# A change to a kernel

A Trainium2 kernel in Tile for eight cores. Each change is traced through the code before it is run; then its result is given, and at the end why.

## The inputs

From the reference program:

~~~python
D_MODEL = 2048
BATCH = 1
SEQ = 256
DEPTH = 1
GRID_W = 64
HEAD_DIM = 128
NA_HEADS = 4
NA_WIN_R = 8
NA_WIN_C = 16
DA_HEADS = 4
DA_QK_DIM = 64
DA_V_DIM = 2 * DA_QK_DIM
DA_BLOCK = 128
GDN_HEADS = 8
GDN_DK = 128
GDN_DV = 128
GDN_CONV = 5
GDN_CHUNK = 64
N_BRANCHES = 3
FFN_HIDDEN = (((8 * D_MODEL + 2) // 3 + 255) // 256) * 256
RMS_EPS = 1e-6
NA_W = NA_HEADS * HEAD_DIM
DA_QK_W = DA_HEADS * 2 * DA_QK_DIM
DA_V_W = DA_HEADS * DA_V_DIM
GDN_K_W = GDN_HEADS * GDN_DK
GDN_V_W = GDN_HEADS * GDN_DV
GDN_CONV_CH = 2 * GDN_K_W + GDN_V_W
IN_SIZES = (NA_W, NA_W, NA_W, DA_QK_W, DA_QK_W, DA_V_W, GDN_K_W, GDN_K_W, GDN_V_W, GDN_V_W, 2 * GDN_HEADS, 2 * GDN_HEADS)
IN_WIDTH = sum(IN_SIZES)
kernel_name = "hybrid_natten_diffattn_gdn_block"
~~~

The reference program's inputs, by name, type and shape, before any split over the cores:

~~~text
x: bfloat16 [1, 256, 2048]
c: bfloat16 [1, 2048]
ada_w: bfloat16 [1, 2048, 12288]
ada_b: bfloat16 [1, 12288]
norm1_g: bfloat16 [1, 2048]
norm2_g: bfloat16 [1, 2048]
w_in: bfloat16 [1, 2048, 7200]
gate_w: bfloat16 [1, 2048, 6144]
gate_b: bfloat16 [1, 6144]
na_qnorm_g: bfloat16 [1, 128]
na_knorm_g: bfloat16 [1, 128]
na_rpb: bfloat16 [1, 4, 15, 31]
da_qnorm_g: bfloat16 [1, 64]
da_knorm_g: bfloat16 [1, 64]
da_lambda: bfloat16 [1, 4, 64]
da_subln_g: bfloat16 [1, 128]
gdn_conv_w: bfloat16 [1, 5, 3072]
gdn_a_log: bfloat16 [1, 2, 8]
gdn_dt_bias: bfloat16 [1, 2, 8]
gdn_norm_g: bfloat16 [1, 128]
w_branch_a: bfloat16 [1, 512, 2048]
w_branch_b: bfloat16 [1, 512, 2048]
w_branch_c: bfloat16 [1, 1024, 2048]
w_out: bfloat16 [1, 2048, 2048]
ffn_w1: bfloat16 [1, 2048, 5632]
ffn_w3: bfloat16 [1, 2048, 5632]
ffn_w2: bfloat16 [1, 5632, 2048]
~~~

## The kernel

This version passes the check below.

~~~python
import math
import numpy as np
import ml_dtypes
from concourse import bass, mybir
BF = mybir.dt.bfloat16
F32 = mybir.dt.float32
A = mybir.AluOpType
F = mybir.ActivationFunctionType
RG = [list(range(8))]
ALL = ("core_a", "core_b", "hbm")
EPS = 1e-6
def input_shard_spec():
    return {k: (None, None, ALL) for k in ("w_branch_a", "w_branch_b", "w_branch_c", "w_out", "ffn_w1", "ffn_w3", "ffn_w2")}
def _consts():
    bf = ml_dtypes.bfloat16
    p = np.arange(128)
    i = np.arange(256)
    ident = np.eye(128)
    tf = [(p[:, None] + 128 * c <= i[None]).astype(float) for c in range(2)]
    tb = [(p[:, None] + 128 * c >= i[None]).astype(float) for c in range(2)]
    lf = []
    for l in range(7):
        b = 1 << l
        r, c = p[:, None], p[None]
        lf.append(((r // (2 * b) == c // (2 * b)) & ((r // b) % 2 == 1) & ((c // b) % 2 == 0)).astype(float))
    lb = [m.T for m in lf]
    flip = np.kron(np.eye(2), np.eye(64)[::-1])
    cst = np.concatenate(tf + tb + lf + lb + [flip], axis=1).astype(bf)
    typ = np.zeros((8, 128, 8), np.float32)
    mty = np.zeros((8, 128, 128), np.float32)
    amask = np.zeros((8, 128, 2, 256), np.float32)
    for r in range(8):
        na = r < 4
        typ[r, :, 0] = na
        typ[r, :, 1] = not na
        if na:
            typ[r, :, 2] = 128 ** -0.5
            typ[r, :, 4] = 1.0
            mty[r] = 1.0 / 128
        else:
            typ[r, :64, 2] = 0.125
            typ[r, 64:, 3] = 0.125
            typ[r, :, 5] = 0.8
            mty[r, :64, :64] = 1.0 / 64
            mty[r, 64:, 64:] = 1.0 / 64
        for t in range(2):
            q = t * 128 + p
            if na:
                qc, kc = q % 64, i % 64
                st = np.clip(qc - 8, 0, 48)
                ok = (kc[None] >= st[:, None]) & (kc[None] < st[:, None] + 16)
                amask[r, :, t] = np.where(ok, 0.0, -1e9)
            else:
                amask[r, :, t] = -(2.0 ** (-2.0 * (r - 3))) * np.abs(q[:, None] - i[None])
    return ident.astype(bf), cst, typ, mty.astype(bf), amask.reshape(8, 128, 512).astype(bf)
class Fill:
    def __init__(self):
        self.q = []
        self.sec = None
        self.need = 0
    def step_sec(self):
        try:
            self.need = next(self.sec)
        except StopIteration:
            self.sec = None
    def one(self):
        while self.q:
            try:
                next(self.q[0])
                break
            except StopIteration:
                self.q.pop(0)
        if self.sec is not None:
            self.need -= 1
            if self.need <= 0:
                self.step_sec()
    def fill(self, n):
        for _ in range(n):
            self.one()
    def run(self, gen):
        for n in gen:
            self.fill(n)
    def drain(self):
        while self.q or self.sec is not None:
            self.one()
def kernel(tc, ins, outs):
    nc = tc.nc
    idn_n, cst_n, typ_n, mty_n, amask_n = _consts()
    cons = dict(idn=nc.inline_tensor(idn_n, name="c_idn"), cst=nc.inline_tensor(cst_n, name="c_cst"),
                typ=nc.inline_tensor(typ_n, name="c_typ"), mty=nc.inline_tensor(mty_n, name="c_mty"),
                amask=nc.inline_tensor(amask_n, name="c_amask"))
    pids = (nc.sync.partition_id(), nc.scalar.partition_id(), nc.gpsimd.partition_id(), nc.vector.partition_id())
    with tc.sbuf_pool(name="keep", bufs=1) as K, tc.sbuf_pool(name="wts", bufs=1) as W, \
            tc.psum_pool(name="ps", bufs=8) as P:
        g = {}
        def kt(name, shape, dt=BF):
            g[name] = K.tile(shape, dt, name=name)
            return g[name]
        hT = kt("hT", [128, 16, 256])
        kt("modS", [128, 4], F32)
        kt("modG", [128, 8, 4], F32)
        kt("w4s", [128, 2, 32])
        kt("w4", [128, 8, 2, 32])
        kt("yaS", [128, 256])
        kt("yaG", [128, 8, 256])
        kt("ycS", [128, 256])
        kt("ycG", [128, 8, 256])
        g["mgS"] = [K.tile([128, 256], BF, name=f"mgS{c}") for c in range(2)]
        g["mgG"] = [K.tile([128, 8, 256], BF, name=f"mgG{c}") for c in range(2)]
        g["x2S"] = [K.tile([128, 257], BF, name=f"x2S{c}") for c in range(2)]
        g["x2G"] = [K.tile([128, 8, 257], BF, name=f"x2G{c}") for c in range(2)]
        kt("ssS", [1, 256], F32)
        kt("ssG", [8, 256], F32)
        g["gS"] = [K.tile([128, 256], BF, name=f"gS{j}") for j in range(6)]
        g["fS"] = [K.tile([128, 256], BF, name=f"fS{t}") for t in range(2)]
        hv = [hT[:, 8 * c:8 * c + 8, :] for c in range(2)]
        g["gG"] = [t[:] for t in g["mgG"]] + [g["yaG"][:], g["ycG"][:]] + hv
        g["fG"] = [t[:].rearrange("p r c -> p (r c)")[:, 0:2048].rearrange("p (r c) -> p r c", r=8) for t in g["x2G"]]
        shared = [t[:] for t in [g["modG"], g["w4"], g["yaG"], g["ycG"]] + g["mgG"] + g["x2G"] + [g["ssG"], hT]]
        with tc.collective(replica_groups=RG, shared_outs=shared, sems=17) as cc:
            sems = list(cc.sems)
            def gather(dst, src, pat="R p c -> S p R c"):
                s = sems.pop(0)
                inc = cc.remote_dma_broadcast_einops(dst, src, remote_sem=s, repeat=pat)
                cc.wait_inc(s, inc, acquire=[dst])
            E_ = mybir.EngineType
            with tc.manual_schedule(engines={E_.PE, E_.Activation, E_.SP, E_.Pool}):
                _body(tc, ins, outs, nc, K, W, P, gather, pids, cons, g)
def _body(tc, ins, outs, nc, K, W, P, gather, pids, cons, g):
    V, S, G, T, SP = nc.vector, nc.scalar, nc.gpsimd, nc.tensor, nc.sync
    pid, pida, pidg, pidv = pids
    hT = g["hT"]
    kt_view = lambda ap: ap.rearrange("(k p) c -> p k c", p=128)
    ds = lambda r, mul, base, n: bass.ds(r * mul + base, n)
    X = mybir.AxisListType.X
    def ps(shape, dt=F32):
        return P.tile(shape, dt, name="ps", tag="ps")
    def w8(name):
        return W.tile([128, 4608], BF, name=name, tag="w8", bufs=6)
    def wtile():
        return W.tile([128, 2816], BF, name="win", tag="win", bufs=8)
    idn = K.tile([128, 128], BF, name="idn")
    ident = idn[:]
    cst = K.tile([128, 1024 + 15 * 128], BF, name="cst")
    TF = [cst[:, 0:256], cst[:, 256:512]]
    TB = [cst[:, 512:768], cst[:, 768:1024]]
    LM = [[cst[:, 1024 + (d * 7 + l) * 128: 1024 + (d * 7 + l + 1) * 128] for l in range(7)] for d in range(2)]
    flip = cst[:, 1024 + 14 * 128:]
    vc = K.tile([16, 128], BF, name="vc")
    va = K.tile([32, 128], BF, name="va")
    vb = K.tile([8, 128], BF, name="vb")
    v2 = K.tile([16, 256], BF, name="v2")
    typ = K.tile([128, 8], F32, name="typ")
    mty = K.tile([128, 128], BF, name="mty")
    amask = K.tile([128, 2, 256], BF, name="amask")
    rpbt = K.tile([128, 2, 4, 64], BF, name="rpbt")
    lamt = K.tile([128, 2, 2, 64], BF, name="lamt")
    alog = K.tile([128, 2], BF, name="alog")
    dtb = K.tile([128, 2], BF, name="dtb")
    xo = K.tile([128, 2, 256], BF, name="xo")
    epsT = K.tile([128, 1], F32, name="epsT")
    V.memset(epsT[:], EPS)
    for t_ in (va, vb, v2):
        V.memset(t_[:], 0.0)
    S.dma_start(out=vc[:], in_=ins["c"][0].rearrange("(a b) -> a b", a=16))
    S.dma_start(out=ident, in_=cons["idn"][:, :])
    S.dma_start(out=v2[0:6, :], in_=ins["ada_b"][0].rearrange("(s c) -> s c", s=6)[:, ds(pida, 256, 0, 256)])
    S.dma_start(out=va[0:16, :], in_=ins["norm1_g"][0].rearrange("(a b) -> a b", a=16))
    S.preload_act_table_set("natural_log_exp_and_others")
    win = ins["w_in"][0]
    w4s, w4 = g["w4s"], g["w4"]
    G.dma_start(out=w4s[:], in_=win[ds(pidg, 256, 0, 256), 7168:7200].rearrange("(k p) c -> p k c", p=128))
    for s_ in range(3):
        G.dma_start(out=va[16 + 5 * s_:21 + 5 * s_, :], in_=ins["gdn_conv_w"][0][:, ds(pidg, 128, 1024 * s_, 128)])
    G.dma_start(out=alog[:], in_=ins["gdn_a_log"][0][:, ds(pidg, 1, 0, 1)].rearrange("a b -> (a b)").partition_broadcast(128))
    G.dma_start(out=dtb[:], in_=ins["gdn_dt_bias"][0][:, ds(pidg, 1, 0, 1)].rearrange("a b -> (a b)").partition_broadcast(128))
    G.dma_start(out=v2[6:9, :], in_=ins["gate_b"][0].rearrange("(s c) -> s c", s=3)[:, ds(pidg, 256, 0, 256)])
    G.dma_start(out=v2[9:10, :], in_=ins["norm2_g"][0:1, ds(pidg, 256, 0, 256)])
    gather(w4[:], w4s[:], "R p k c -> S p R k c")
    def late_smalls():
        G.dma_start(out=typ[:], in_=cons["typ"][ds(pidg, 1, 0, 1), :, :].rearrange("a p c -> p (a c)"))
        G.dma_start(out=lamt[:], in_=ins["da_lambda"][0].rearrange("(a b) c -> a b c", a=2).partition_broadcast(128))
        G.dma_start(out=vb[0:1, :], in_=ins["gdn_norm_g"][0:1, :])
        G.dma_start(out=vb[1:2, :], in_=ins["na_qnorm_g"][0:1, :])
        G.dma_start(out=vb[2:3, :], in_=ins["na_knorm_g"][0:1, :])
        for h_ in range(2):
            G.dma_start(out=vb[3:4, 64 * h_:64 * h_ + 64], in_=ins["da_qnorm_g"][0:1, :])
            G.dma_start(out=vb[4:5, 64 * h_:64 * h_ + 64], in_=ins["da_knorm_g"][0:1, :])
        G.dma_start(out=vb[5:6, :], in_=ins["da_subln_g"][0:1, :])
        G.dma_start(out=mty[:], in_=cons["mty"][ds(pidg, 1, 0, 1), :, :].rearrange("a p c -> p (a c)"))
        G.dma_start(out=amask[:].rearrange("p a b -> p (a b)"), in_=cons["amask"][ds(pidg, 1, 0, 1), :, :].rearrange("a p c -> p (a c)"))
        for qr in range(4):
            src = bass.AP(ins["na_rpb"], (pidg % 4) * 465 + (7 - qr) * 31 - 48, [[1, 64], [31, 4], [1, 64]])
            G.dma_start(out=rpbt[64 * (qr % 2):64 * (qr % 2) + 64, qr // 2, :, :], in_=src)
    ada = kt_view(ins["ada_w"][0])
    gk = kt_view(ins["gate_w"][0])
    wk = kt_view(win)
    P3 = ((0, 3), (3, 6), (6, 9), (9, 12), (12, 16))
    P2 = tuple((a, a + 2) for a in range(0, 16, 2))
    PM = ((0, 3), (3, 6), (6, 9), (9, 12), (12, 14), (14, 16))
    def load_cols(name, src, pieces=P3):
        t = w8(name)
        v = t[:, 0:4096].rearrange("p (k c) -> p k c", k=16)
        for a, b in pieces:
            SP.dma_start(out=v[:, a:b, :], in_=src(a, b))
        return v
    load_ada = lambda sec, pieces=P3: load_cols(f"ada{sec}", lambda a, b: ada[:, a:b, ds(pid, 256, 2048 * sec, 256)], pieces)
    load_gate = lambda br, pieces=P3: load_cols(f"gate{br}", lambda a, b: gk[:, a:b, ds(pid, 256, 2048 * br, 256)], pieces)
    def load_win(colf, pieces=P3):
        v = wtile()[:, 0:2048].rearrange("p (k c) -> p k c", k=16)
        for a, b in pieces:
            SP.dma_start(out=v[:, a:b, :], in_=wk[:, a:b, bass.ds(colf, 128)])
        return v
    xin = ins["x"][0].rearrange("(t p) c -> p t c", p=128)
    x = [wtile()[:, 0:2048] for _ in range(2)]
    for t_ in range(2):
        for a in range(0, 2048, 1024):
            SP.dma_start(out=x[t_][:, a:a + 1024], in_=xin[:, t_, a:a + 1024])
    ada_sh1 = load_ada(0)
    ada_sc1 = load_ada(1)
    acol = lambda off: pid * 128 + (pid // 4) * 1024 + off
    w_k = load_win(pid * 128 + 4096, P2)
    w_q = load_win(pid * 128 + 3072)
    def load_cst(a, b):
        SP.dma_start(out=cst[:, a:b], in_=cons["cst"][:, a:b])
    load_cst(0, 512)
    load_cst(512, 1024)
    w_v = load_win(pid * 128 + 5120)
    load_cst(1024, 1920)
    load_cst(1920, 2944)
    w_aq = load_win(acol(0))
    w_ak = load_win(acol(512))
    w_av = load_win(acol(1024))
    w_g = [load_gate(0)]
    w_z = load_win(pid * 128 + 6144)
    w_g.append(load_gate(1))
    w_g.append(load_gate(2))
    SP.dma_start(out=xo[:], in_=xin[:, :, ds(pid, 256, 0, 256)])
    t = w8("wbr")
    w_br = t[:, 0:4096].rearrange("p (k c) -> p k c", k=16)
    for wi, n, o in (("w_branch_a", 4, 0), ("w_branch_b", 4, 4), ("w_branch_c", 8, 8)):
        for h_ in range(0, n, 2):
            SP.dma_start(out=w_br[:, o + h_:o + h_ + 2, :], in_=kt_view(ins[wi][0])[:, h_:h_ + 2, :])
    ada_gt1 = load_ada(2, PM)
    w_o = load_cols("wout", lambda a, b: kt_view(ins["w_out"][0])[:, a:b, :], PM)
    ada_sc2 = load_ada(4, PM)
    w1v, w3v = kt_view(ins["ffn_w1"][0]), kt_view(ins["ffn_w3"][0])
    w13 = {}
    def load_w13(ks):
        for k in ks:
            v = wtile()[:].rearrange("p (a w c) -> p a w c", a=2, w=2)
            for a in range(2):
                SP.dma_start(out=v[:, a, 0, :], in_=w1v[:, k + 2 * a, :])
                SP.dma_start(out=v[:, a, 1, :], in_=w3v[:, k + 2 * a, :])
                w13[k + 2 * a] = v[:, a]
    load_w13((0, 4))
    ada_sh2 = load_ada(3, PM)
    load_w13((8, 12, 1, 5, 9, 13))
    ada_gt2 = load_ada(5)
    w2 = ins["ffn_w2"][0].rearrange("(r h) c -> r h c", r=8)
    w2t = []
    for s_, rs in enumerate(((0, 1, 2), (3, 4, 5), (6, 7))):
        t = w8(f"w2_{s_}")
        v = t[:].rearrange("p (k c) -> p k c", c=256)
        for n, r_ in enumerate(rs):
            for a, b in ((0, 3), (3, 5)):
                SP.dma_start(out=v[:, 5 * n + a:5 * n + b, :], in_=w2[r_, 128 * a:128 * b, :].rearrange("(j p) c -> p j c", p=128))
        SP.dma_start(out=v[0:64, 15:15 + len(rs), :], in_=w2[rs[0]:rs[0] + len(rs), 640:704, :].rearrange("r p c -> p r c"))
        w2t.append(v)
    def w2at(r_, j):
        s_, n = divmod(r_, 3)
        return w2t[s_][:, 5 * n + j, :] if j < 5 else w2t[s_][0:64, 15 + n, :]
    def sig3(dst, tmp):
        S.activation(tmp, tmp, F.Exp, scale=-1.0)
        S.activation(tmp, tmp, F.Ln, bias=1.0)
        S.activation(dst, tmp, F.Exp, scale=-1.0)
    ssx = K.tile([128, 4], F32, name="ssx")
    rsx = K.tile([128, 2], F32, name="rsx")
    junk = hT[:].rearrange("p (t k) c -> p t (k c)", t=2)
    S.activation(junk[:, 0, :], x[0], F.Square, accum_out=ssx[:, 0:1])
    V.scalar_tensor_tensor(junk[:, 1, 0:1024], x[1][:, 0:1024], 1.0, x[1][:, 0:1024], A.mult, A.mult, accum_out=ssx[:, 1:2])
    S.activation(rsx[:, 0:1], ssx[:, 0:1], F.Ln, bias=epsT[:], scale=1.0 / 2048)
    S.activation(rsx[:, 0:1], rsx[:, 0:1], F.Exp, scale=-0.5)
    S.activation(junk[:, 1, 1024:2048], x[1][:, 1024:2048], F.Square, accum_out=ssx[:, 2:3])
    V.tensor_tensor(ssx[:, 3:4], ssx[:, 1:2], ssx[:, 2:3], A.add)
    S.activation(rsx[:, 1:2], ssx[:, 3:4], F.Ln, bias=epsT[:], scale=1.0 / 2048)
    S.activation(rsx[:, 1:2], rsx[:, 1:2], F.Exp, scale=-0.5)
    dg = [K.tile([128, 128], BF, name=f"dg{t_}") for t_ in range(2)]
    for t_ in range(2):
        V.tensor_scalar(dg[t_][:], ident, rsx[:, t_:t_ + 1], None, A.mult)
    def xtrans(t_):
        for k4 in range(4):
            pt = ps([128, 4, 128])
            for j in range(4):
                T.matmul(pt[:, j, :], x[t_][:, (4 * k4 + j) * 128:(4 * k4 + j + 1) * 128], dg[t_][:], start=True, stop=True)
            (S.copy if k4 % 2 else V.tensor_copy)(hT[:, 4 * k4:4 * k4 + 4, 128 * t_:128 * t_ + 128], pt[:])
    cT = ps([128, 16], BF)
    T.transpose(cT[:], vc[:], ident[0:16, 0:16])
    cc_ = K.tile([128, 16], F32, name="cc_")
    V.tensor_scalar(cc_[:], cT[:], -40.0, None, A.max)
    csg = K.tile([128, 16], F32, name="csg")
    cx = K.tile([128, 16], F32, name="cx")
    V.tensor_copy(cx[:], cc_[:])
    xtrans(0)
    xtrans(1)
    sig3(csg[:], cx[:])
    csil = K.tile([128, 16], BF, name="csil")
    V.tensor_tensor(csil[:], csg[:], cc_[:], A.mult)
    v2T = ps([128, 2, 16], BF)
    for j in range(2):
        T.transpose(v2T[:, j, :], v2[:, 128 * j:128 * j + 128], ident[0:16, 0:16])
    vv2 = K.tile([128, 2, 16], F32, name="vv2")
    V.tensor_copy(vv2[:], v2T[:])
    vaT = ps([128, 32], BF)
    T.transpose(vaT[:], va[:], ident[0:32, 0:32])
    vva = K.tile([128, 32], F32, name="vva")
    V.tensor_copy(vva[:], vaT[:])
    def ada_cols(wts, out_ps, o0):
        for j in range(2):
            for k in range(16):
                T.matmul(out_ps[:, o0 + j:o0 + j + 1], wts[:, k, 128 * j:128 * j + 128], csil[:, k:k + 1], start=k == 0, stop=k == 15)
    modS, modG = g["modS"], g["modG"]
    mp = ps([128, 4])
    ada_cols(ada_sh1, mp, 0)
    ada_cols(ada_sc1, mp, 2)
    V.tensor_tensor(modS[:, 0:2], mp[:, 0:2], vv2[:, :, 0], A.add)
    V.tensor_tensor(modS[:, 2:4], mp[:, 2:4], vv2[:, :, 1], A.add)
    gather(modG[:], modS[:])
    late_smalls()
    g1s = K.tile([128, 8, 2], F32, name="g1s")
    V.scalar_tensor_tensor(g1s[:], modG[:, :, 2:4], 1.0, vva[:, 0:16].rearrange("p (a b) -> p a b", b=2), A.add, A.mult)
    for k in range(16):
        sc_, sh_ = g1s[:, k // 2, k % 2:k % 2 + 1], modG[:, k // 2, k % 2:k % 2 + 1]
        if k % 3 == 2:
            S.activation(hT[:, k, :], hT[:, k, :], F.Identity, bias=sh_, scale=sc_)
        else:
            V.tensor_scalar(hT[:, k, :], hT[:, k, :], sc_, sh_, A.mult, A.add)
    with tc.sbuf_pool(name="early", bufs=1) as E:
        _mix(tc, nc, E, K, ps, hT, sig3, gather, g, locals())
    with tc.sbuf_pool(name="late", bufs=1, reuse_waits="tile") as L:
        mix = L.tile([128, 16, 128], BF, name="mix")
        for k in list(range(0, 16, 2)) + list(range(1, 16, 2)):
            V.tensor_copy(mix[:, k, :].rearrange("p (w c) -> p w c", w=2), w13[k][:, :, 640:704])
        mgG, x2S, x2G, gS, gG, fS, fG = (g[n] for n in ("mgG", "x2S", "x2G", "gS", "gG", "fS", "fG"))
        mp2 = ps([128, 8])
        mod2 = K.tile([128, 4, 2], F32, name="mod2")
        pxo = ps([128, 2, 256])
        for ct in range(2):
            for t_ in range(2):
                T.matmul(pxo[:, ct, 128 * t_:128 * t_ + 128], xo[:, t_, 128 * ct:128 * ct + 128], ident, start=True, stop=True)
        xrT = L.tile([128, 2, 256], F32, name="xrT")
        S.copy(xrT[:], pxo[:])
        for n, (sec, wt) in enumerate(((2, ada_gt1), (4, ada_sc2), (3, ada_sh2))):
            ada_cols(wt, mp2, 2 * n)
            V.tensor_tensor(mod2[:, n, :], mp2[:, 2 * n:2 * n + 2], vv2[:, :, sec], A.add)
        s2g = K.tile([128, 2], F32, name="s2g")
        V.scalar_tensor_tensor(s2g[:], mod2[:, 1, :], 1.0, vv2[:, :, 9], A.add, A.mult)
        for ct in range(2):
            V.tensor_copy(x2S[ct][:, 256:257], mod2[:, 2, ct:ct + 1])
        onc = L.tile([128, 1], BF, name="onc")
        V.memset(onc[:], 1.0)
        on8 = L.tile([8, 128], F32, name="on8")
        V.memset(on8[:], 1.0 / 2048)
        x2 = L.tile([128, 2, 256], F32, name="x2")
        pss = ps([1, 256])
        pwo = [ps([128, 256]) for _ in range(2)]
        def wo(ct, kp):
            for r_ in range(8):
                T.matmul(pwo[ct][:], w_o[:, 2 * r_ + kp, 128 * ct:128 * ct + 128], mgG[kp][:, r_, :], start=kp == 0 and r_ == 0, stop=kp == 1 and r_ == 7)
        wo(0, 0)
        wo(1, 0)
        sqs = []
        for ct in range(2):
            wo(ct, 1)
            V.scalar_tensor_tensor(x2[:, ct, :], pwo[ct][:], mod2[:, 0, ct:ct + 1], xrT[:, ct, :], A.mult, A.add)
            V.tensor_scalar(x2S[ct][:, 0:256], x2[:, ct, :], s2g[:, ct:ct + 1], None, A.mult)
            gather(x2G[ct][:], x2S[ct][:])
            sq = L.tile([128, 256], BF, name=f"xsq{ct}")
            S.activation(sq[:], x2[:, ct, :], F.Square)
            sqs.append(sq)
        for ct in range(2):
            T.matmul(pss[:], onc[:], sqs[ct][:], start=ct == 0, stop=ct == 1)
        ssS, ssG = g["ssS"], g["ssG"]
        V.tensor_copy(ssS[:], pss[:])
        gather(ssG[:], ssS[:], "R p c -> S (R p) c")
        onf = L.tile([128, 128], F32, name="onf")
        V.memset(onf[:], 0.5)
        idf = L.tile([128, 128], F32, name="idf")
        V.tensor_copy(idf[:], ident)
        x2n = L.tile([128, 2, 256], F32, name="x2n")
        px = ps([128, 2, 256])
        for t_ in range(2):
            for ct in range(2):
                T.transpose(px[:, t_, 128 * ct:128 * ct + 128], x2[:, ct, 128 * t_:128 * t_ + 128], idf[:])
        S.copy(x2n[:], px[:])
        pu = {}
        rb = L.tile([128, 256], F32, name="rb")
        def rb_calc():
            prb = ps([128, 256])
            T.matmul(prb[:], on8[:], ssG[:], start=True, stop=True)
            S.activation(rb[:], prb[:], F.Ln, bias=epsT[:])
            S.activation(rb[:], rb[:], F.Exp, scale=-0.5)
            S.preload_act_table_set("exp_and_others")
        def up(u, par):
            if u not in pu:
                pu[u] = ps([128, 257])
            for r_ in range(8):
                k = 2 * r_ + par
                w = w13[k][:, u % 2, 128 * (u // 2):128 * (u // 2) + 128] if u < 10 else mix[:, k, :]
                T.matmul(pu[u][:], w, x2G[par][:, r_, :], start=par == 0 and r_ == 0, stop=par == 1 and r_ == 7)
        def glu(j):
            n = 128 if j < 5 else 64
            bh = L.tile([128, 2], F32, name="bh", bufs=2)
            b2 = L.tile([128, 1], F32, name="b2", bufs=2)
            t1 = L.tile([128, 256], F32, name="t1", bufs=2)
            t3 = L.tile([128, 256], F32, name="t3", bufs=2)
            if j < 5:
                p1, p3 = pu[2 * j][:], pu[2 * j + 1][:]
                V.tensor_tensor(t1[:], p1[:, 0:256], rb[:], A.mult)
                V.tensor_copy(bh[:, 0:1], p1[:, 256:257])
            else:
                p1 = pu[10][:]
                p3s = L.tile([64, 257], F32, name="p3s")
                S.copy(p3s[:], p1[64:128, :])
                p3 = p3s[:]
                V.tensor_tensor(t1[0:64], p1[0:64, 0:256], rb[0:64], A.mult)
                V.tensor_copy(bh[0:64, 0:1], p1[0:64, 256:257])
            V.tensor_scalar(bh[0:n, 1:2], bh[0:n, 0:1], 0.5, None, A.mult)
            th = L.tile([128, 256], F32, name="fth", bufs=2)
            S.activation(th[0:n], t1[0:n], F.Tanh, bias=bh[0:n, 1:2], scale=0.5)
            u1 = L.tile([128, 256], F32, name="fu", bufs=2)
            S.activation(u1[0:n], t1[0:n], F.Identity, bias=bh[0:n, 0:1])
            V.tensor_tensor(t3[0:n], p3[0:n, 0:256], rb[0:n], A.mult)
            V.tensor_copy(b2[0:n], p3[0:n, 256:257])
            V.scalar_tensor_tensor(u1[0:n], th[0:n], 1.0, u1[0:n], A.add, A.mult)
            V.scalar_tensor_tensor(gS[j][0:n], t3[0:n], b2[0:n], u1[0:n], A.add, A.mult)
            gather(gG[j][0:n], gS[j][0:n])
        for u in range(6):
            up(u, 0)
        for u in range(6):
            up(u, 1)
            if u == 0:
                rb_calc()
            if u % 2:
                glu(u // 2)
        for u in range(6, 11):
            up(u, 0)
            up(u, 1)
            if u == 7:
                glu(3)
            if u == 9:
                glu(4)
        glu(5)
        ada_cols(ada_gt2, mp2, 6)
        V.tensor_tensor(mod2[:, 3, :], mp2[:, 6:8], vv2[:, :, 5], A.add)
        pgt = ps([128, 256])
        for ct in range(2):
            dgt = L.tile([128, 128], F32, name=f"dgt{ct}")
            V.tensor_scalar(dgt[:], idf[:], mod2[:, 3, ct:ct + 1], None, A.mult)
            T.matmul(pgt[:, 128 * ct:128 * ct + 128], onf[:], dgt[:], start=True, stop=True)
        gt2b = L.tile([128, 256], F32, name="gt2b")
        S.copy(gt2b[:], pgt[:])
        outv = outs[0][0].rearrange("(t p) c -> t p c", p=128)
        for t_ in range(2):
            pd = ps([128, 256])
            for j in range(6):
                n = 128 if j < 5 else 64
                for r_ in range(8):
                    T.matmul(pd[:], gG[j][0:n, r_, 128 * t_:128 * t_ + 128], w2at(r_, j), start=j == 0 and r_ == 0, stop=j == 5 and r_ == 7)
            fm = L.tile([128, 256], F32, name=f"fm{t_}")
            V.tensor_tensor(fm[:], pd[:], gt2b[:], A.mult)
            V.tensor_tensor(fS[t_][:], fm[:], x2n[:, t_, :], A.add)
            gather(fG[t_], fS[t_][:])
            SP.dma_start(out=outv[t_], in_=fG[t_].rearrange("p r c -> p (r c)"))
def _mix(tc, nc, E, K, ps, hT, sig3, gather, g, env):
    V, S, G, T = nc.vector, nc.scalar, nc.gpsimd, nc.tensor
    w4, typ, mty, amask, rpbt, lamt, alog, dtb, epsT, vva, vv2, vb = (
        env[k] for k in "w4 typ mty amask rpbt lamt alog dtb epsT vva vv2 vb".split())
    TF, TB, LM, flip, ident, pidv, X = (env[k] for k in "TF TB LM flip ident pidv X".split())
    w_k, w_q, w_v, w_aq, w_ak, w_av, w_z, w_g, w_br = (
        env[k] for k in "w_k w_q w_v w_aq w_ak w_av w_z w_g w_br".split())
    FL = Fill()
    def et(name, shape=(128, 256), dt=BF, bufs=1):
        return E.tile(list(shape), dt, name=name, tag=name, bufs=bufs)
    def projT(wt, pt):
        for k in range(16):
            T.matmul(pt, wt[:, k, :], hT[:, k, :], start=k == 0, stop=k == 15)
            yield
    ones = et("ones", (128, 128))
    V.memset(ones[:], 1.0)
    raw = [et(f"raw{s_}", (128, 260)) for s_ in range(3)]
    cd = [et(f"cd{s_}", (128, 5, 128)) for s_ in range(3)]
    for s_ in (1, 0, 2):
        V.memset(raw[s_][:], 0.0)
        for i_ in range(5):
            V.tensor_scalar(cd[s_][:, i_, :], ident, vva[:, 16 + 5 * s_ + i_:17 + 5 * s_ + i_], None, A.mult)
    pk = ps([128, 256])
    for _ in projT(w_k, pk[:]):
        pass
    lgp = ps([128, 2, 32])
    for c in range(2):
        for k in range(16):
            T.matmul(lgp[:, c, :], hT[:, k, 128 * c:128 * c + 128], w4[:, k // 2, k % 2, :], start=k == 0, stop=k == 15)
    V.tensor_copy(raw[1][:, 2:258], pk[:])
    lg = et("lg", (128, 2, 4), F32)
    V.tensor_copy(lg[:], lgp[:].rearrange("p c (g h) -> p c g h", h=8)[:, :, :, bass.ds(pidv, 1)].rearrange("p c g h -> p c (g h)"))
    beta = et("beta", (128, 2, 2), F32)
    bx = et("bx", (128, 2, 2), F32)
    V.tensor_scalar(bx[:], lg[:, :, 0:2], -40.0, None, A.max)
    av = et("av_", (128, 2, 2), F32)
    V.tensor_tensor(av[:], lg[:, :, 2:4], dtb[:].unsqueeze(1).broadcast_to([128, 2, 2]), A.add)
    aab = et("aab", (128, 2, 2), F32)
    S.activation(aab[:], av[:], F.Abs)
    S.activation(aab[:], aab[:], F.Exp, scale=-1.0)
    nA = et("nA", (128, 2), F32)
    S.activation(nA[:], alog[:], F.Exp)
    S.activation(aab[:], aab[:], F.Ln, bias=1.0)
    sig3(beta[:], bx[:])
    sp_ = et("sp_", (128, 2, 2), F32)
    V.scalar_tensor_tensor(sp_[:], av[:], 0.0, aab[:], A.max, A.add)
    gg = et("gg", (128, 2, 2), F32)
    V.scalar_tensor_tensor(gg[:], sp_[:], -1.0, nA[:].unsqueeze(1).broadcast_to([128, 2, 2]), A.mult, A.mult)
    ghl = et("ghl", (128, 2, 2, 2))
    V.tensor_copy(ghl[:, :, :, 0], gg[:])
    V.tensor_tensor(ghl[:, :, :, 1], gg[:], ghl[:, :, :, 0], A.subtract)
    gB = et("gB", (128, 8, 128))
    V.tensor_copy(gB[:], ghl[:].rearrange("p c d h -> p (c d h)").unsqueeze(2).broadcast_to([128, 8, 128]))
    def qproj():
        pq = ps([128, 256])
        yield from projT(w_q, pq[:])
        V.tensor_copy(raw[0][:, 2:258], pq[:])
    ngb = vv2[:, :, 6:9]
    gth = {}
    def gate(b):
        for ct in range(2):
            pg = ps([128, 256])
            for k in range(16):
                T.matmul(pg[:], w_g[b][:, k, 128 * ct:128 * ct + 128], hT[:, k, :], start=k == 0, stop=k == 15)
                yield
            xg = et("xg", dt=F32, bufs=2)
            V.tensor_scalar(xg[:], pg[:], ngb[:, ct, b:b + 1], -40.0, A.add, A.max)
            t_ = et(f"gth{b}{ct}")
            sig3(t_[:], xg[:])
            gth[b, ct] = t_
    def silu(dst, src, shape=(128, 256)):
        xc = et("xc", dt=F32, bufs=2)
        xs = et("xs", dt=F32, bufs=2)
        V.tensor_scalar(xc[:], src, -40.0, None, A.max)
        S.activation(xs[:], xc[:], F.Exp, scale=-1.0)
        yield
        S.activation(xs[:], xs[:], F.Ln, bias=1.0)
        yield
        S.activation(xs[:], xs[:], F.Exp, scale=-1.0)
        V.tensor_tensor(dst, xs[:], xc[:], A.mult)
    vn = et("vn", (128, 2, 128))
    def vproj():
        pv = ps([128, 256])
        yield from projT(w_v, pv[:])
        V.tensor_copy(raw[2][:, 2:258], pv[:])
    def vconv():
        pcv = ps([128, 2, 128])
        for c in range(2):
            for i_ in range(5):
                T.matmul(pcv[:, c, :], raw[2][:, i_ + 128 * c:i_ + 128 * c + 128], cd[2][:, i_, :], start=i_ == 0, stop=i_ == 4)
                if i_ % 2:
                    yield
        for _ in silu(vn[:].rearrange("p a b -> p (a b)"), pcv[:].rearrange("p a b -> p (a b)")):
            pass
    apj = {}
    def aproj(nm, w):
        p_ = ps([128, 256])
        yield from projT(w, p_[:])
        apj[nm] = et(f"ap{nm}", dt=F32)
        V.tensor_copy(apj[nm][:], p_[:])
        apj[nm + "sq"] = et(f"asq{nm}")
        S.activation(apj[nm + "sq"][:], p_[:], F.Square)
    avn = et("avn", (128, 2, 128))
    def avproj():
        pav = ps([128, 2, 128])
        for c in range(2):
            for k in range(16):
                T.matmul(pav[:, c, :], hT[:, k, 128 * c:128 * c + 128], w_av[:, k, :], start=k == 0, stop=k == 15)
                if k % 2:
                    yield
        V.tensor_copy(avn[:], pav[:])
        FL.sec = attn()
    z2 = et("z2")
    def zproj():
        pz = ps([128, 256])
        yield from projT(w_z, pz[:])
        for _ in silu(z2[:], pz[:]):
            pass
    def attn():
        vbT = ps([128, 8], BF)
        T.transpose(vbT[:], vb[:], ident[0:8, 0:8])
        vvb = et("vvb", (128, 8), F32)
        g["vvb"] = vvb
        V.tensor_copy(vvb[:], vbT[:])
        gains = et("gains", (128, 4), F32)
        gt_ = et("gt_", (128, 2), F32)
        V.tensor_scalar(gt_[:], vvb[:, 3:5], typ[:, 1:2], None, A.mult)
        V.scalar_tensor_tensor(gt_[:], vvb[:, 1:3], typ[:, 0:1], gt_[:], A.mult, A.add)
        V.tensor_scalar(gains[:, 0:2], typ[:, 2:4], gt_[:, 0:1], None, A.mult)
        V.tensor_copy(gains[:, 2:3], gt_[:, 1:2])
        V.scalar_tensor_tensor(gains[:, 3:4], vvb[:, 5:6], typ[:, 1:2], typ[:, 0:1], A.mult, A.add)
        le = et("le", (128, 2), F32)
        lpr = et("lpr", (128, 2, 64), F32)
        V.tensor_tensor(lpr[:], lamt[:, :, 0, :], lamt[:, :, 1, :], A.mult)
        V.tensor_reduce(le[:], lpr[:], X, A.add)
        S.activation(le[:], le[:], F.Exp)
        cf = et("cf", (128, 2), F32)
        V.memset(cf[:], 1.0)
        V.tensor_tensor(cf[:, 1:2], le[:, 1:2], le[:, 0:1], A.subtract)
        V.scalar_tensor_tensor(cf[:, 1:2], cf[:, 1:2], -0.2, typ[:, 1:2], A.add, A.mult)
        spn = ps([128, 2, 256])
        for n, nm in enumerate(("q", "k")):
            T.matmul(spn[:, n, :], mty[:], apj[nm + "sq"][:], start=True, stop=True)
        pbi = ps([128, 512])
        T.matmul(pbi[:], flip, rpbt[:].rearrange("p a b c -> p (a b c)"), start=True, stop=True)
        bias = et("abias", (128, 2, 256))
        V.scalar_tensor_tensor(bias[:].rearrange("p a b -> p (a b)"), pbi[:], typ[:, 0:1], amask[:].rearrange("p a b -> p (a b)"), A.mult, A.add)
        arn = et("rn2", (128, 2, 256), F32)
        S.activation(arn[:], spn[:], F.Ln, bias=epsT[:])
        yield 4
        S.activation(arn[:], arn[:], F.Exp, scale=-0.5)
        akT = et("akT")
        V.scalar_tensor_tensor(akT[:], apj["k"][:], gains[:, 2:3], arn[:, 1, :], A.mult, A.mult)
        qm = []
        for m in range(2):
            o_ = et(f"aqT{m}")
            V.scalar_tensor_tensor(o_[:], apj["q"][:], gains[:, m:m + 1], arn[:, 0, :], A.mult, A.mult)
            qm.append(o_)
        yield 10
        pss, nmx, pr, sm, am = [], [], [], [], []
        for t_ in range(2):
            p_ = ps([128, 2, 256])
            for m in range(2):
                T.matmul(p_[:, m, :], qm[m][:, 128 * t_:128 * t_ + 128], akT[:], start=True, stop=False)
                T.matmul(p_[:, m, :], ident, bias[:, t_, :], start=False, stop=True)
            pss.append(p_)
            nmx.append(et(f"nmx{t_}", (128, 2), F32))
            V.tensor_reduce(nmx[t_][:], p_[:], X, A.max, negate=True)
            yield 6
        for t_ in range(2):
            pr.append(et(f"pr{t_}", (128, 2, 256)))
            sm.append(et(f"sm{t_}", (128, 2), F32))
            for m in range(2):
                S.activation(pr[t_][:, m, :], pss[t_][:, m, :], F.Exp, bias=nmx[t_][:, m:m + 1], accum_out=sm[t_][:, m:m + 1])
            rc = et(f"rc{t_}", (128, 2), F32)
            V.reciprocal(rc[:], sm[t_][:])
            V.tensor_tensor(rc[:], rc[:], cf[:], A.mult)
            t0 = et(f"pt0{t_}")
            V.tensor_scalar(t0[:], pr[t_][:, 0, :], rc[:, 0:1], None, A.mult)
            am.append(et(f"am{t_}"))
            V.scalar_tensor_tensor(am[t_][:], pr[t_][:, 1, :], rc[:, 1:2], t0[:], A.mult, A.add)
            yield 8
        ATp = ps([128, 2, 256], BF)
        at = et("at", (128, 2, 256))
        for t_ in range(2):
            for k in range(2):
                T.transpose(ATp[:, k, 128 * t_:128 * t_ + 128], am[t_][:, 128 * k:128 * k + 128], ident)
        V.tensor_copy(at[:], ATp[:])
        yield 5
        po = ps([128, 256])
        for k in range(2):
            T.matmul(po[:], avn[:, k, :], at[:, k, :], start=k == 0, stop=k == 1)
        sq = et("sqo")
        S.activation(sq[:], po[:], F.Square, scale=128 ** -0.5)
        yield 4
        sp2 = ps([128, 256])
        T.matmul(sp2[:], ones[:], sq[:], start=True, stop=True)
        rn = et("rno", dt=F32)
        S.activation(rn[:], sp2[:], F.Ln, bias=epsT[:])
        S.activation(rn[:], rn[:], F.Exp, scale=-0.5)
        V.tensor_scalar(rn[:], rn[:], typ[:, 5:6], typ[:, 4:5], A.mult, A.add)
        V.scalar_tensor_tensor(g["yaS"][:], po[:], gains[:, 3:4], rn[:], A.mult, A.mult)
        gather(g["yaG"][:], g["yaS"][:])
    insts = [(0, 0), (0, 1), (1, 0), (1, 1)]
    rng = {(0, 0): (0, 256), (0, 1): (128, 256), (1, 1): (0, 256), (1, 0): (0, 128)}
    qkT = {s_: et(f"qkT{s_}") for s_ in (1, 0)}
    def qkpath(s_):
        pc = ps([128, 256])
        for i_ in range(5):
            T.matmul(pc[:], cd[s_][:, i_, :], raw[s_][:, i_:i_ + 256], start=i_ == 0, stop=i_ == 4)
        kk = et(f"kk{s_}")
        it = silu(kk[:], pc[:])
        for _ in range(3):
            next(it, None)
            yield 2
        sq = et(f"sqk{s_}")
        V.tensor_tensor(sq[:], kk[:], kk[:], A.mult)
        yield 6
        spn = ps([128, 256])
        T.matmul(spn[:], ones[:], sq[:], start=True, stop=True)
        rn = et("rnk", dt=F32)
        S.activation(rn[:], spn[:], F.Ln, bias=epsT[:])
        S.activation(rn[:], rn[:], F.Exp, scale=-0.5)
        V.scalar_tensor_tensor(qkT[s_][:], kk[:], 1.0 if s_ else 128 ** -0.5, rn[:], A.mult, A.mult)
    Ed = {}
    def decays():
        gcp = ps([128, 2, 2, 2])
        T.matmul(gcp[:, 0, 0, :], TF[0][:, 0:128], ghl[:, 0, 0, :], start=True, stop=True)
        T.matmul(gcp[:, 1, 0, :], TF[0][:, 128:256], ghl[:, 0, 0, :], start=True, stop=False)
        T.matmul(gcp[:, 1, 0, :], TF[1][:, 128:256], ghl[:, 1, 0, :], start=False, stop=True)
        T.matmul(gcp[:, 1, 1, :], TB[1][:, 128:256], ghl[:, 1, 1, :], start=True, stop=True)
        T.matmul(gcp[:, 0, 1, :], TB[1][:, 0:128], ghl[:, 1, 1, :], start=True, stop=False)
        T.matmul(gcp[:, 0, 1, :], TB[0][:, 0:128], ghl[:, 0, 1, :], start=False, stop=True)
        gcol = et("gcol", (128, 2, 2), F32)
        V.tensor_reduce(gcol[:], gcp[:], X, A.add)
        for d in range(2):
            grp = ps([128, 256])
            n = 0
            for c in range(2):
                for h in range(2):
                    T.matmul(grp[:], gB[:, c * 4 + d * 2 + h, :], (TF, TB)[d][c], start=n == 0, stop=n == 3)
                    n += 1
            for c in range(2):
                lo, hi = rng[d, c]
                ar = et("ar", dt=F32, bufs=2)
                V.tensor_scalar(ar[:, lo:hi], grp[:, lo:hi], gcol[:, c, d:d + 1], 0.0, A.subtract, A.min)
                Ed[d, c] = et(f"E{d}{c}")
                S.activation(Ed[d, c][:, lo:hi], ar[:, lo:hi], F.Exp)
    def gdn():
        yield from qkpath(1)
        decays()
        yield 8
        kkp = ps([128, 2, 256])
        for c in range(2):
            T.matmul(kkp[:, c, :], qkT[1][:, 128 * c:128 * c + 128], qkT[1][:], start=True, stop=True)
        AT = {}
        for d, c in insts:
            lo, hi = rng[d, c]
            AT[d, c] = et(f"AT{d}{c}")
            V.scalar_tensor_tensor(AT[d, c][:, lo:hi], kkp[:, c, lo:hi], beta[:, c, d:d + 1], Ed[d, c][:, lo:hi], A.mult, A.mult)
        yield 4
        id4 = et("id4", (128, 2, 2, 128))
        V.tensor_copy(id4[:].rearrange("p a b c -> p (a b) c"), ident.unsqueeze(1).broadcast_to([128, 4, 128]))
        TU = [id4, id4]
        qp = qkpath(0)
        PT = {}
        for l in range(7):
            yn = []
            for d in range(2):
                pt = ps([128, 2, 128])
                for c in range(2):
                    T.matmul(pt[:, c, :], AT[d, c][:, 128 * c:128 * c + 128], TU[d][:, c, 0, :], start=True, stop=True)
                y_ = et(f"yn{d}", (128, 2, 128), bufs=2)
                V.scalar_tensor_tensor(y_[:], pt[:], -1.0, LM[d][l].unsqueeze(1).broadcast_to([128, 2, 128]), A.mult, A.mult)
                yn.append(y_)
                yield 2
            next(qp, None)
            nTU = []
            flat = lambda t_: t_[:].rearrange("p a b c -> p (a b c)")
            for d in range(2):
                pn = ps([128, 2, 2, 128])
                if d:
                    T.matmul(flat(pn), ident, flat(TU[d]), start=True, stop=False)
                nt = et(f"tu{d}", (128, 2, 2, 128), bufs=2)
                for c in range(2):
                    Tm, Um = TU[d][:, c, 0, :], TU[d][:, c, 1, :]
                    if l < 6:
                        T.matmul(pn[:, c, 0, :], Um, yn[d][:, c, :], start=not d, stop=not d)
                    T.matmul(pn[:, c, 1, :], yn[d][:, c, :], Um, start=not d, stop=not d or c == 1)
                o = 0 if l < 6 else 1
                if d:
                    S.copy(nt[:, :, o:2, :], pn[:, :, o:2, :])
                else:
                    V.tensor_tensor(nt[:, :, o:2, :], pn[:, :, o:2, :], TU[d][:, :, o:2, :], A.add)
                nTU.append(nt)
                yield 2
            TU = nTU
            if l == 4:
                kqp = ps([128, 2, 256])
                for c in range(2):
                    T.matmul(kqp[:, c, :], qkT[1][:, 128 * c:128 * c + 128], qkT[0][:], start=True, stop=True)
            if l >= 5:
                for d, c in insts[2 * (l - 5):2 * (l - 5) + 2]:
                    lo, hi = rng[d, c]
                    PT[d, c] = et(f"PT{d}{c}")
                    V.scalar_tensor_tensor(PT[d, c][:, lo:hi], kqp[:, c, lo:hi], beta[:, c, d:d + 1], Ed[d, c][:, lo:hi], A.mult, A.mult)
                    sl = slice(128 * c, 128 * c + 128)
                    V.tensor_tensor(PT[d, c][:, sl], PT[d, c][:, sl], (TF, TB)[d][c][:, sl], A.mult)
        Z = {}
        order = {0: (0, 1), 1: (1, 0)}
        for step in range(2):
            rhs = {}
            for d in range(2):
                c = order[d][step]
                if step == 0:
                    rhs[d] = vn[:, c, :]
                else:
                    c0 = order[d][0]
                    pr_ = ps([128, 128])
                    T.matmul(pr_[:], AT[d, c0][:, 128 * c:128 * c + 128], Z[d, c0][:], start=True, stop=True)
                    r_ = et(f"r{d}", (128, 128))
                    V.tensor_tensor(r_[:], vn[:, c, :], pr_[:], A.subtract)
                    rhs[d] = r_[:]
            if step:
                yield 5
            for d in range(2):
                c = order[d][step]
                pz_ = ps([128, 128])
                T.matmul(pz_[:], TU[d][:, c, 1, :], rhs[d], start=True, stop=True)
                Z[d, c] = et(f"Z{d}{c}", (128, 128))
                (S.copy if d else V.tensor_copy)(Z[d, c][:], pz_[:])
            yield 5
        pog = ps([128, 256])
        seq = [(0, 0), (1, 1), (0, 1), (1, 0)]
        for n, (d, c) in enumerate(seq):
            lo, hi = rng[d, c]
            T.matmul(pog[:, lo:hi], Z[d, c][:], PT[d, c][:, lo:hi], start=n == 0, stop=n == 3)
        sq = et("sqo")
        S.activation(sq[:], pog[:], F.Square, scale=128 ** -0.5)
        oz = et("oz", dt=F32)
        yield 4
        while "vvb" not in g or zgen in FL.q:
            yield 1
        V.scalar_tensor_tensor(oz[:], pog[:], g["vvb"][:, 0:1], z2[:], A.mult, A.mult)
        sp2 = ps([128, 256])
        T.matmul(sp2[:], ones[:], sq[:], start=True, stop=True)
        rn = et("rno", dt=F32)
        S.activation(rn[:], sp2[:], F.Ln, bias=epsT[:])
        S.activation(rn[:], rn[:], F.Exp, scale=-0.5)
        V.tensor_tensor(g["ycS"][:], oz[:], rn[:], A.mult)
        gather(g["ycG"][:], g["ycS"][:])
        yield 1
    zgen = zproj()
    FL.q = [qproj(), vproj(), aproj("q", w_aq), vconv(), aproj("k", w_ak), avproj(), gate(0), zgen, gate(1), gate(2)]
    FL.run(gdn())
    FL.drain()
    acc = []
    yaG, ycG = g["yaG"], g["ycG"]
    def prod(b, ct):
        pb = ps([128, 256])
        ks = ((0, 4), (4, 8), (8, 16))[b]
        for k in range(*ks):
            src = yaG[:, k, :] if k < 8 else ycG[:, k - 8, :]
            T.matmul(pb[:], w_br[:, k, 128 * ct:128 * ct + 128], src, start=k == ks[0], stop=k == ks[1] - 1)
        return pb
    for ct in range(2):
        ms = []
        for b in range(2):
            pb = prod(b, ct)
            m_ = et("xc" if b else "xs", dt=F32, bufs=2)
            V.tensor_tensor(m_[:], gth[b, ct][:], pb[:], A.mult)
            ms.append(m_)
        V.tensor_tensor(ms[0][:], ms[0][:], ms[1][:], A.add)
        acc.append(ms[0])
    for ct in range(2):
        pb = prod(2, ct)
        m_ = et("xc", dt=F32, bufs=2)
        V.tensor_tensor(m_[:], gth[2, ct][:], pb[:], A.mult)
        V.tensor_tensor(g["mgS"][ct][:], acc[ct][:], m_[:], A.add)
        gather(g["mgG"][ct][:], g["mgS"][ct][:])
~~~

## The check

Each version is built for the chip and then run in the instruction-level simulator with its race detector on. The run must end, and the outputs must be finite and agree with the reference within bounds. A version can fail by a data race, a semaphore race, a deadlock, NaN or inf, wrong values, a read of memory that it has not written, or a refusal by the build. The simulator fills memory that was never written with NaN and refuses most reads of bytes that still belong to an earlier tile. Tile gives a tile its slot at its first write; tiles of one tag take their slots in the order in which the code first writes them, while other ready work may be reordered; a deadlock over slots is found when the kernel is built. The race detector takes semaphore waits and drains, with what follows from them, as order. Queue order serves between TensorE's matmuls and transposes, except in the row-tile case below; on another engine it does not order a compute instruction's write after an earlier compute instruction's read, whatever the distance. It also counts as data races, when nothing orders them, two engines on one PSUM bank and 32-partition quadrant, reads included; two matmuls from different row tiles of one tiling mode into one bank and quadrant; and two Pool instructions in which different Q7 cores both read or both write the same 16 partitions, the cores being counted from each operand's start partition. A wait on an engine's compute instruction covers its earlier compute instructions. Most reads of SBUF or PSUM bytes last written under another tensor's name are refused, padding included.

## Change 1, to the kernel above

~~~diff
--- before.py
+++ after.py
@@ -225,13 +225,13 @@
         SP.dma_start(out=cst[:, a:b], in_=cons["cst"][:, a:b])
     load_cst(0, 512)
     load_cst(512, 1024)
+    w_g = [load_gate(0)]
     w_v = load_win(pid * 128 + 5120)
     load_cst(1024, 1920)
     load_cst(1920, 2944)
     w_aq = load_win(acol(0))
     w_ak = load_win(acol(512))
     w_av = load_win(acol(1024))
-    w_g = [load_gate(0)]
     w_z = load_win(pid * 128 + 6144)
     w_g.append(load_gate(1))
     w_g.append(load_gate(2))
@@ -243,7 +243,6 @@
             SP.dma_start(out=w_br[:, o + h_:o + h_ + 2, :], in_=kt_view(ins[wi][0])[:, h_:h_ + 2, :])
     ada_gt1 = load_ada(2, PM)
     w_o = load_cols("wout", lambda a, b: kt_view(ins["w_out"][0])[:, a:b, :], PM)
-    ada_sc2 = load_ada(4, PM)
     w1v, w3v = kt_view(ins["ffn_w1"][0]), kt_view(ins["ffn_w3"][0])
     w13 = {}
     def load_w13(ks):
@@ -254,8 +253,10 @@
                 SP.dma_start(out=v[:, a, 1, :], in_=w3v[:, k + 2 * a, :])
                 w13[k + 2 * a] = v[:, a]
     load_w13((0, 4))
+    ada_sc2 = load_ada(4, PM)
+    load_w13((8, 12))
     ada_sh2 = load_ada(3, PM)
-    load_w13((8, 12, 1, 5, 9, 13))
+    load_w13((1, 5, 9, 13))
     ada_gt2 = load_ada(5)
     w2 = ins["ffn_w2"][0].rearrange("(r h) c -> r h c", r=8)
     w2t = []
@@ -339,8 +340,6 @@
         _mix(tc, nc, E, K, ps, hT, sig3, gather, g, locals())
     with tc.sbuf_pool(name="late", bufs=1, reuse_waits="tile") as L:
         mix = L.tile([128, 16, 128], BF, name="mix")
-        for k in list(range(0, 16, 2)) + list(range(1, 16, 2)):
-            V.tensor_copy(mix[:, k, :].rearrange("p (w c) -> p w c", w=2), w13[k][:, :, 640:704])
         mgG, x2S, x2G, gS, gG, fS, fG = (g[n] for n in ("mgG", "x2S", "x2G", "gS", "gG", "fS", "fG"))
         mp2 = ps([128, 8])
         mod2 = K.tile([128, 4, 2], F32, name="mod2")
@@ -443,6 +442,9 @@
                 rb_calc()
             if u % 2:
                 glu(u // 2)
+            if u == 3:
+                for k in range(16):
+                    V.tensor_copy(mix[:, k, :].rearrange("p (w c) -> p w c", w=2), w13[k][:, :, 640:704])
         for u in range(6, 11):
             up(u, 0)
             up(u, 1)
@@ -531,17 +533,16 @@
         V.tensor_copy(raw[0][:, 2:258], pq[:])
     ngb = vv2[:, :, 6:9]
     gth = {}
-    def gate(b):
-        for ct in range(2):
-            pg = ps([128, 256])
-            for k in range(16):
-                T.matmul(pg[:], w_g[b][:, k, 128 * ct:128 * ct + 128], hT[:, k, :], start=k == 0, stop=k == 15)
-                yield
-            xg = et("xg", dt=F32, bufs=2)
-            V.tensor_scalar(xg[:], pg[:], ngb[:, ct, b:b + 1], -40.0, A.add, A.max)
-            t_ = et(f"gth{b}{ct}")
-            sig3(t_[:], xg[:])
-            gth[b, ct] = t_
+    def gate(b, ct):
+        pg = ps([128, 256])
+        for k in range(16):
+            T.matmul(pg[:], w_g[b][:, k, 128 * ct:128 * ct + 128], hT[:, k, :], start=k == 0, stop=k == 15)
+            yield
+        xg = et("xg", dt=F32, bufs=2)
+        V.tensor_scalar(xg[:], pg[:], ngb[:, ct, b:b + 1], -40.0, A.add, A.max)
+        t_ = et(f"gth{b}{ct}")
+        sig3(t_[:], xg[:])
+        gth[b, ct] = t_
     def silu(dst, src, shape=(128, 256)):
         xc = et("xc", dt=F32, bufs=2)
         xs = et("xs", dt=F32, bufs=2)
@@ -780,6 +781,8 @@
                     V.scalar_tensor_tensor(PT[d, c][:, lo:hi], kqp[:, c, lo:hi], beta[:, c, d:d + 1], Ed[d, c][:, lo:hi], A.mult, A.mult)
                     sl = slice(128 * c, 128 * c + 128)
                     V.tensor_tensor(PT[d, c][:, sl], PT[d, c][:, sl], (TF, TB)[d][c][:, sl], A.mult)
+        while vgen in FL.q:
+            yield 1
         Z = {}
         order = {0: (0, 1), 1: (1, 0)}
         for step in range(2):
@@ -825,7 +828,9 @@
         gather(g["ycG"][:], g["ycS"][:])
         yield 1
     zgen = zproj()
-    FL.q = [qproj(), vproj(), aproj("q", w_aq), vconv(), aproj("k", w_ak), avproj(), gate(0), zgen, gate(1), gate(2)]
+    vgen = vconv()
+    FL.q = [qproj(), gate(0, 0), vproj(), gate(0, 1), vgen, aproj("q", w_aq), aproj("k", w_ak), avproj(), zgen,
+            gate(1, 0), gate(1, 1), gate(2, 0), gate(2, 1)]
     FL.run(gdn())
     FL.drain()
     acc = []
~~~

### Trace

1. The hunks, in order.
 - `w_g = [load_gate(0)]` moves ahead of `w_v`: one tile of tag `w8` (bufs=6) on the SP queue, relative to tag `win` (bufs=8).
 - `ada_sc2 = load_ada(4, PM)` moves behind `load_w13((0, 4))`.
 - `load_w13((8, 12))` goes before `ada_sh2`, `(1, 5, 9, 13)` after.
 - The 16 copies into `mix` move from the top of "late" to after `glu(1)` at `u == 3`.
 - `gate(b)` becomes `gate(b, ct)`, one generator per half; tags `ps`, `xg`, `gth{b}{ct}`.
 - `while vgen in FL.q: yield 1` is added before the `Z` stage.
 - `FL.q` is reordered; `vgen` is named.

2. Does the `w8` slot order close a cycle? First writes run ada0, ada1, gate0, gate1, gate2, wbr, ada2, wout, ada4, ada3, ada5, w2_0, w2_1, w2_2, the same sequence as before. Six are fresh. Then ada2 needs ada0 released, wout ada1, ada4 gate0, ada3 gate1, ada5 gate2, w2_0 wbr, w2_1 ada2, w2_2 ada4. gate0 is the third tile and waits for nobody, so its earlier place holds up nothing.

3. The `win` order: x0, x1, w_k, w_q, w_v, w_aq, w_ak, w_av are fresh (8). w_z needs x0; w13 tile 0 needs x1, 4 needs w_k, 8 needs w_q, 12 needs w_v, 1 needs w_aq, 5 needs w_ak, 9 needs w_av, 13 needs w_z. SP runs in code order inside `manual_schedule`, so each wait blocks all later loads. Does a reader inside `_mix` need a load behind such a wait? `_mix` reads w_k through w_z, the gates and `w_br`. All of these are issued before `ada_gt1`, and only w_z among them waits, on x0, which is read by `xtrans` and `Square` before `_mix`. The waits after that (gate0, w_q, w_v, gate1, w_aq and so on) are for `_mix` matmuls that need nothing later on SP. The first late readers, `ada_cols(ada_gt1)`, sc2 and sh2, come after all of those on PE. No cycle.

4. Are names defined before use? `load_gate` precedes its new call, `w13` and `load_w13` exist before `load_w13((8, 12))`, and the keys still cover 0..15: (0,2),(4,6),(8,10),(12,14),(1,3),(5,7),(9,11),(13,15). `ada_sc2` is bound before `_body` uses it. `vgen` and `zgen` are closure names of `_mix`, bound before `FL.run(gdn())` starts the body.

5. `mix`: who reads it before the moved copies? `w = ... if u < 10 else mix[:, k, :]` reads it only at u = 10, in the loop `range(6, 11)`, after the `u == 3` trip. All 16 k are written, each full 128 columns (w=2 by 64), so no unwritten byte is read. Sources are columns 640:704 of each w13 row of 704. `up(0, 1)` already needs the odd k tiles, and no 18th `win` tile exists to overwrite them (8+1+8 = 17). VectorE is outside the manual engines; Tile tracks the write-then-read to PE. The tile takes its slot later in the pool, but its 4096 bytes were already part of "late". The operands are SBUF to SBUF, one input.

6. Fill arithmetic: does `qkpath(0)` still see `raw[0]`? Fills before its first `next(qp)`: 2+2+2+6 in `qkpath(1)`, 8, 4, then 2+2 at l=0, which is 28. `qproj` has 16 yields and ends in fill 17. It remains first in the queue. Closed.

7. `vn`: who writes it before `Z`? The queue is now 16 (qproj) + 16 (gate 0,0) + 16 (vproj) + 16 (gate 0,1) = 64, then `vconv` with 4 yields (i_ = 1, 3 for two c), ending in fill 69. Each l costs 8 fills, so seven give 24 + 56 = 80 at the `Z` stage. 69 is below 80; the new `while` is false on arrival and would also have forced the order. `raw[2]` is copied at the end of `vproj`, ahead of `vgen`. If the loop did run, each `yield 1` calls `one()`, which pops a finished generator, so it ends.

8. `attn` starts when `avproj` ends: 68 + 16 + 16 + 16 = 116 yields, so in fill 117, where `FL.sec` is set and stepped at once, writing `g["vvb"]`. Both `aproj` have ended by then, so `apj` holds q, k and squares. `gdn` reaches its last wait at 80+5+5+5+4 = 99 and loops until `zgen`, whose 16 yields follow, leaves in fill 133. Both conditions become true; no endless loop.

9. Single-slot tags shared by `attn` and `gdn`: is `sqo` or `rno` claimed while its earlier tile has a later reader? `gdn` writes `sqo` at about fill 95 and reads it in the `sp2` matmul at about 133. `attn` steps at 117, 121, 131, 137, 143, 151, 159, 164, 168; its `sqo` write is at 164, beyond the `gdn` read. `rno` follows at 133 and 168. Neither closes a cycle. The two-slot `xc`/`xs`: `qkpath(0)` holds a pair from fill 28 to 44, `vconv` uses one at 69, `zproj` at 133; no three overlap. `xg` is still written and consumed whole within one step.

10. PSUM with eight slots: can PE wait for a slot whose last reader is behind it? In the l loop the live tiles are two `pt`, then two `pn`, `pc` (l=0) or `spn` (l=4) of `qkpath(0)`, `kqp` from l=4 once `spn` is read, plus one filler tile: at most six. During the wait loop: `pog`, `pz`, and `vbT`, `spn`, `pbi` of `attn`: five. Later `pog`, `sp2`, one `pg`, two `pss`. In "late" the six `pu`, `mp2` and `prb` make eight, as many as there are slots, and the moved copies use no PSUM. No blocking.

11. `gather` pops semaphores in code order: w4, modG, ya, yc, two mg, two x2, ss, six g, two f = 17, matching `sems=17`. With fill 133 against 168, yc goes out before ya on every core alike, and each wait carries its own semaphore. Does a remote write into `hT` (as `gG[4]`, `gG[5]`) meet a peer's late gate matmul? `FL.drain()` puts every gate before `prod`, and the peer's `x2S` depends on later PE matmuls; the Trainium skill's TensorE page says matmuls complete in program order. `glu` needs every peer's `x2G`, so the reads are over.

12. Values: each `gate(b, ct)` keeps its 16-step group, `start=k == 0`, in its own bank; all six `gth` keys are filled by `drain()` before `prod`. The arithmetic is unchanged.

13. Weighing: no fault was met. The riskiest access is the read of `vn` in the `Z` stage, closed by the fill count 69 against 80 and by `while vgen in FL.q`. Next is the `mix` read at u = 10, closed by the copies at `u == 3`. The forecast is that the version passes.

Verdict before the run: it passes the check (chance of passing: 92 in 100).

### Result

The version passed the check.

## Why change 1 passed

A near version read memory that it had not written, or went out of bounds:

~~~text
concourse.bass_interp.WorkerFailure: Worker process crashed during simulation: 1 (exit code 1), 2 (exit code 1), 3 (exit code 1), 4 (exit code 1), 5 (exit code 1), 6 (exit code 1), 7 (exit code 1), 8 (exit code 1)
Worker 1 raised RuntimeError: Attempt to read data for sbuf tensor vn_659 (id: 107) accessed memory that's uninitialized
(The other workers' errors are in this exception's `raised`, and on stderr.)
~~~

From that version to this one:

~~~diff
--- before.py
+++ after.py
@@ -534,15 +534,14 @@
     ngb = vv2[:, :, 6:9]
     gth = {}
-    def gate(b):
-        for ct in range(2):
-            pg = ps([128, 256])
-            for k in range(16):
-                T.matmul(pg[:], w_g[b][:, k, 128 * ct:128 * ct + 128], hT[:, k, :], start=k == 0, stop=k == 15)
-                yield
-            xg = et("xg", dt=F32, bufs=2)
-            V.tensor_scalar(xg[:], pg[:], ngb[:, ct, b:b + 1], -40.0, A.add, A.max)
-            t_ = et(f"gth{b}{ct}")
-            sig3(t_[:], xg[:])
-            gth[b, ct] = t_
+    def gate(b, ct):
+        pg = ps([128, 256])
+        for k in range(16):
+            T.matmul(pg[:], w_g[b][:, k, 128 * ct:128 * ct + 128], hT[:, k, :], start=k == 0, stop=k == 15)
+            yield
+        xg = et("xg", dt=F32, bufs=2)
+        V.tensor_scalar(xg[:], pg[:], ngb[:, ct, b:b + 1], -40.0, A.add, A.max)
+        t_ = et(f"gth{b}{ct}")
+        sig3(t_[:], xg[:])
+        gth[b, ct] = t_
     def silu(dst, src, shape=(128, 256)):
         xc = et("xc", dt=F32, bufs=2)
@@ -783,4 +782,6 @@
                     sl = slice(128 * c, 128 * c + 128)
                     V.tensor_tensor(PT[d, c][:, sl], PT[d, c][:, sl], (TF, TB)[d][c][:, sl], A.mult)
+        while vgen in FL.q:
+            yield 1
         Z = {}
         order = {0: (0, 1), 1: (1, 0)}
@@ -828,5 +829,7 @@
         yield 1
     zgen = zproj()
-    FL.q = [qproj(), gate(0), vproj(), aproj("q", w_aq), vconv(), aproj("k", w_ak), avproj(), zgen, gate(1), gate(2)]
+    vgen = vconv()
+    FL.q = [qproj(), gate(0, 0), vproj(), gate(0, 1), vgen, aproj("q", w_aq), aproj("k", w_ak), avproj(), zgen,
+            gate(1, 0), gate(1, 1), gate(2, 0), gate(2, 1)]
     FL.run(gdn())
     FL.drain()
~~~

The place most likely to break was the first read of `vn`, in `rhs[d] = vn[:, c, :]` at step 0 of the `Z` stage. `vn` is written only by the `silu` call at the end of `vconv`, which runs as queue filler, so the write precedes the read only if enough fills have been spent.

In the near version the queue was `qproj(), gate(0), vproj(), aproj("q", w_aq), vconv()`: 16 + 32 + 16 + 16 + 4 = 84 yields ahead of that write, which therefore falls in fill 85. `gdn` reaches the `Z` stage after 24 fills plus seven levels of 8, which is 80. The matmul on `vn` was traced first, and the simulator reported `vn_659` as uninitialized.

In this version `FL.q = [qproj(), gate(0, 0), vproj(), gate(0, 1), vgen, ...` puts 68 yields before the write, so it comes by fill 69. `while vgen in FL.q:` followed by `yield 1` would hold the read back even if the count were wrong. The rule comes from the code and the message: a consumer must be traced after its producer.

The `mix` copies stay ahead of their only reader, `mix[:, k, :]` at `u` = 10, and the SP load order still has no wait that blocks a reader in `_mix`.

On a chip. No chip run of this version is shown, and a pass in the simulator leaves that open.

The trace in hindsight. The forecast was right. Step 7 decided it: 69 against 80, plus the new loop, and the near version's 84 yields show the same count failing.

Step 6's sum is right: 12 + 8 + 4 + 4 is 28. Step 2's chain is right in every link, from ada2 on ada0 to w2_2 on ada4. Step 11 is off in one detail: its list puts ya before yc, but `gather` pops a semaphore when it is called, and by the step's own fills, 133 against 168, yc comes first. Every core traces the same order, so its conclusion holds.

Step 10's "five" during the wait loop holds: `pz` is the tile of `zproj`, the filler at the head of the queue from fill 117 on, while the tiles of `gdn` named `pz_` are already copied out. With `pog`, `vbT`, `spn` and `pbi` that makes five, below eight. The pass settles the slot and semaphore doubts of steps 3, 10 and 11 for the simulator.

To carry over. When filler generators are reordered or split, count the yields before each producer ends against the fills spent before its consumer is traced, or look for a loop that waits until the producer has left the queue.
